# Two mixed-attention mixture-of-experts layers, then dense, pooling and dilated-attention blocks

A Trainium2 kernel in raw Bass, and a series of changes to it. Each change is traced through the code, then its result is given.

The sync engine loads weight tiles into `stage`; ScalarE and VectorE split each into a high and a low part, and TensorE forms three products per tile in PSUM. In each of the `L` layers, 64 attention units run with the `DEEP` setting; the later dilated part runs its units with `WIDE`. A unit passes from `scores` on TensorE to `mask_scores` on VectorE, `exps` on ScalarE, normalisation on VectorE, `transposes` and `mix` on TensorE, and a high and low split of the output. Semaphores such as `s_full`, `masked`, `p_exp`, `p_norm`, `pt_full` and `o_split` count units and order the engines, and drains order VectorE against itself. Between units VectorE runs 48 top-k rounds on `maskb`, which masks the last 16 units.

## The inputs

The reference program's inputs, by name, type and shape:

~~~text
x: float32 [1, 512, 1024]
w_in: float32 [2, 1024, 1892]
attn_sinks: float32 [2, 8]
c_q_norm_g: float32 [2, 256]
c_kv_norm_g: float32 [2, 128]
w_uq: float32 [2, 256, 384]
w_ukv: float32 [2, 128, 512]
w_out: float32 [2, 1024, 1024]
ln1_g: float32 [2, 1024]
ln1_b: float32 [2, 1024]
w_router: float32 [1024, 16]
router_bias: float32 [16]
w_gate: float32 [2, 16, 1024, 256]
w_up: float32 [2, 16, 1024, 256]
w_down: float32 [2, 16, 256, 1024]
ln2_g: float32 [2, 1024]
ln2_b: float32 [2, 1024]
positions_2: int32 [1, 512]
norm_gain_2: float32 [2, 6, 1024]
ffn_w_gate_2: float32 [2, 2, 1024, 2816]
ffn_w_up_2: float32 [2, 2, 1024, 2816]
ffn_w_down_2: float32 [2, 2, 2816, 1024]
pool_w_in_2: float32 [1, 1024, 1024]
pool_w_group_2: float32 [1, 4, 256, 256]
pool_scale_2: float32 [1, 1024]
pool_w_out_2: float32 [1, 1024, 1024]
kv_norm_gain_2: float32 [1024]
w_k_2: float32 [1024, 1536]
w_v_2: float32 [1024, 1536]
attn_w_q_2: float32 [1, 1024, 1536]
attn_w_o_2: float32 [1, 512, 1024]
~~~

## The kernel

This version passes the check below. Parts that the changes do not touch are left out, as marked.

~~~python
from contextlib import ExitStack
import numpy as np
import concourse.bass as bass
from concourse import mybir
F32, F32R, I32 = mybir.dt.float32, mybir.dt.float32r, mybir.dt.int32
ALU = mybir.AluOpType
ACT = mybir.ActivationFunctionType
AX = mybir.AxisListType
P, T, D, L = 128, 512, 1024, 2
KD = D // P
NT = T // P
HD = 64
ALPHA = float((2 * L) ** 0.25)
LN_EPS, RMS_EPS = 1e-5, 1e-6
TOPK = 128
E, TOKG = 16, 4
RING = 2
SLOT = 12 * P + 32
GK = 11
MASKED = -1.0e30
CAUSAL = -1.0e38
TAKEN = -3.0e38
J_ROPE, N_ROPE, J_UP, J_OUT, N_JOBS = 6, 11, 17, 18, 18 + 8 + 96
A_ROPE, A_UP, A_OUT, A_ROUTER, A_MOE, N_ACC = 6, 17, 25, 33, 34, 130
J_MOE = J_OUT + 8
UNITS = 64
UNITS_D = 64 * 1
W_FULL, W_KR, W_VA, W_VB, W_UP, W_DOWN = KD * P, KD * 64, KD * P, KD * 68, 12 * P, GK * P
TWO_PI = (6.28125, 0.0019350051879882812, 3.019916050561733e-07)
PI_BELOW = 3.1415925
def build_program(nc, a, out):
    gates_dram = nc.dram_tensor("gates_scratch", (E, T), F32, kind="Internal").ap()
    keys_dram = [nc.dram_tensor(f"keys_scratch_{n}", (P, KD * T), F32R, kind="Internal").ap() for n in ("hi", "lo")]
    with ExitStack() as ctx:
        cursor = [(nc.sbuf_base + 63) // 64 * 64]
        def sb(name, shape, dt=F32):
            size = int(np.prod(shape[1:])) * 4
            t = nc.alloc_sbuf_tensor_at(name, shape, dt, offset=cursor[0])
            cursor[0] += (size + 31) // 32 * 32
            assert cursor[0] <= nc.sbuf_usable_end, name
            return t
        def flat(t):
            return t[:, :, :].rearrange("p k t -> p (k t)")
        def one(ap, i):
            return ap[bass.ds(i, 1)].rearrange("a p n -> (a p) n")
# ... lines 46 to 96 left out
        ps = ctx.enter_context(nc.psum_tensor("ps", [P, 8, T], F32))
        STAT, RB, MB = 2, 3, 4
        sem = lambda name: ctx.enter_context(nc.semaphore(name))
# ... lines 100 to 132 left out
        JL, AL = N_JOBS // 2, N_ACC // 2
        SECOND = ["ffn0", "pool", "ffn1", "ffn2", "dilated", "ffn3"]
        PAIRS = {"f": 30, "p": 12, "d": 24}
        JS = {n: L * JL + sum(PAIRS[m[0]] for m in SECOND[:i]) for i, n in enumerate(SECOND)}
        AS = {n: L * AL + JS[n] - L * JL for n in SECOND}
        FILL = {"ffn0": 5, "pool": 6, "pool_out": 7, "ffn1": 8, "ffn2": 9, "dilated": 10, "ffn3": 11}
        NORM = {n: 6 + i for i, n in enumerate(
            ["ffn0", "ffn0_out", "pool", "pool_out", "ffn1", "ffn1_out", "ffn2", "ffn2_out",
             "dilated", "dilated_out", "ffn3", "ffn3_out"])}
        SQ = {n: 8 * (i - 6) + 32 for n, i in NORM.items()}
        X_NEW = {"ffn0": None, "pool": 0, "ffn1": 8, "ffn2": 16, "dilated": 24, "ffn3": 32}
        GAIN = {"ffn0": 0, "ffn0_out": 1, "pool": 2, "pool_out": 3, "ffn1": 4, "ffn1_out": 5, "ffn2": 6,
                "ffn2_out": 7, "dilated": 8, "dilated_out": 9, "ffn3": 10, "ffn3_out": 11, "keys": 12}
        COPIES = 12
        def units():
            for t in range(4):
                for h in range(2):
                    for qt in range(NT):
                        r, k0 = slice(64 * h, 64 * h + 64), max(qt - 1, 0)
                        yield dict(q=heads[r, t, qt * P:qt * P + P], keys=[(heads[r, 4, k0 * P:qt * P + P], 0)],
                                   W=(qt - k0 + 1) * P, mask=mask_a[:, (0 if qt else P):2 * P], scale=0.125,
                                   sink=4 * h + t, v=[va[:, b, 64 * h:64 * h + 64] for b in range(k0, qt + 1)],
                                   row=64 * h, tile=t, at=qt * P)
            for h in range(4):
                for qt in range(NT):
                    yield dict(q=qc[0:96, h, qt * P:qt * P + P], keys=[(kc[0:96, h, 0:qt * P + P], 0)],
                               W=(qt + 1) * P, mask=mask_c[:, (3 - qt) * P:T], scale=96 ** -0.5, sink=None,
                               v=[vc[:, b, 64 * h:64 * h + 64] for b in range(qt + 1)],
                               row=64 * (h % 2), tile=6 + h // 2, at=qt * P)
            for h in range(4):
                for qt in range(NT):
                    r = slice(64 * (h % 2), 64 * (h % 2) + 64)
                    yield dict(q=heads[r, 5 + h // 2, qt * P:qt * P + P], keys=[(heads[r, 7, 0:qt * P + P], 0)],
                               W=(qt + 1) * P, mask=maskb[:, qt, 0:(qt + 1) * P], scale=0.125, sink=None,
                               v=[vb[:, b, 0:64] for b in range(qt + 1)],
                               row=64 * (h % 2), tile=4 + h // 2, at=qt * P)
        def units_d():
            for h in range(2):
                r = slice(64 * h, 64 * h + 64)
                for c in range(4):
                    cols = slice(c * P, c * P + P)
                    yield dict(q=[dq[r, g, cols] for g in range(3)],
                               keys=[(dq[r, 3, :], 0), (dq[r, 4, cols], T), (dq[r, 5, cols], T + P)],
                               W=T + 2 * P, mask=c, scale=0.125, sink=None,
                               v=[dv[:, b, 64 * h:64 * h + 64] for b in range(4)]
                                 + [dv[:, c, g * P + 64 * h:g * P + 64 * h + 64] for g in (1, 2)],
                               row=64 * h, at=c * P)
        def by_class(t, ordered=False):
            return t.rearrange("p (c i) -> p c i", c=4) if ordered else t.rearrange("p (i c) -> p c i", c=4)
        def norm_tile(m):
            return (tmp, rot)[m // 2 % 2][:, m % 2, :]
        UN, UD = list(units()), list(units_d())
        IX = [(qt, h) for qt in range(1, NT) for h in range(4)]
        DEEP = dict(ring=4, scores=3, exps=2, mix=1, o_hi=2, o_lo=3, banks=(2, 3, 0, 1))
        WIDE = dict(ring=2, scores=2, exps=1, mix=0, o_hi=1, o_lo=1, banks=(2, 4))
        waited = sem("waited")
        def hold(eng, sem_, value):
            eng.wait_ge(sem_, value)
            eng.sem_inc(waited, 1)
# ... lines 192 to 194 left out
            def load(jp, s, n, src):
                sp.wait_ge(w_split, 2 * jp + s + 1)
                sp.dma_start(stage[:, s, 0:n], src).then_inc(w_landed[s], 16)
# ... lines 198 to 257 left out
                    def pair(p):
                        with sp.Fori(1, 3) as i:
                            for s in range(2):
                                load(j + p * 5 + i, s, W_FULL, one(a["d_qk"], p * 6 + 2 * i + s))
                        with sp.Fori(0, 2) as i:
                            for s in range(2):
                                load(j + p * 5 + 3 + i, s, KD * 96, one(a["d_v"], p * 4 + 2 * i + s))
# ... lines 265 to 306 left out
        def _(pe):
            def three(o, lh, ll, rh, rl_, start, stop):
                pe.matmul(o, lh, rh, start=start, stop=False)
                pe.matmul(o, lh, rl_, start=False, stop=False)
                return pe.matmul(o, ll, rh, start=False, stop=stop)
            def begin(jp, s, ap, b):
                pe.wait_ge(w_split, 2 * jp + s + 1 + RING)
                pe.wait_ge(acc_free[b], ap + 1)
            def job(jp, s, ap, b, hi, lo, K=KD, M=P, waits=None):
                begin(jp, s, ap, b)
                for k in range(K):
                    if waits is not None:
                        pe.wait_ge(waits[0], waits[1] + k + 1)
                    last = three(ps[0:M, b, :], w_hi[:, s, k * M:k * M + M], w_lo[:, s, k * M:k * M + M],
                                 hi[:, k, :], lo[:, k, :], k == 0, k == K - 1)
                last.then_inc(acc_full, 1)
            def turn(n, b, N, bank):
                pe.wait_ge(v_evacuated, n + 1)
                for t in range(NT):
                    last = pe.transpose(ps[:, bank, t * N:t * N + N], rot[0:N, b, t * P:t * P + P], ident[0:N, 0:N])
                last.then_inc(v_turned, 1)
            def stats(n, tables):
                pe.wait_ge(stat_in, n + 1)
                for i, t in enumerate(tables):
                    for q in range(NT):
                        last = pe.matmul(ps[:, STAT, 4 * i + q:4 * i + q + 1], t[:, q * P:q * P + P], ones[:, 0:1],
                                         start=True, stop=True)
                last.then_inc(stat_full, 1)
            def add_stats(n0, m, values=None):
                pe.wait_ge(sq_ready, n0 + m + 1)
                for q in range(NT):
                    at = slice(q * P, q * P + P)
                    if values is not None:
                        pe.matmul(ps[:, STAT, 0:8], values[:, m, at], pick[:, 8 * q + 32:8 * q + 40],
                                  start=m == 0 and q == 0, stop=False)
                    last = pe.matmul(ps[:, STAT, 0:8], sq[:, m % 2, at], pick[:, 8 * q:8 * q + 8],
                                     start=m == 0 and q == 0 and values is None, stop=m == KD - 1 and q == NT - 1)
                last.then_inc(sq_used, 1)
            def all_stats(n0):
                for m in range(KD):
                    add_stats(n0, m)
            def with_stats(n0, tile_job, values=None):
                for m in range(KD + 2):
                    if m < KD:
                        tile_job(m)
                    if m >= 2:
                        add_stats(n0, m - 2, values)
            def spread(n, banks):
                pe.wait_ge(rstd_ready, n + 1)
                for i, b in enumerate(banks):
                    for q in range(NT):
                        last = pe.matmul(ps[:, b, q * P:q * P + P],
                                         small[:, 4 * i + q:4 * i + q + 1].to_broadcast([P, P]), ident[:, :],
                                         start=True, stop=True)
                last.then_inc(rb_full, 1)
            def scores(un, n, F):
                b = F["banks"][n % len(F["banks"])]
                q = un["q"] if isinstance(un["q"], list) else [un["q"]]
                for i, (k, at) in enumerate(un["keys"]):
                    w = k.shape[-1]
                    last = pe.matmul(ps[:, b + at // T, at % T:at % T + w], q[i], k, start=True, stop=True)
                last.then_inc(s_full, 1)
            def transposes(un, n, c0, probs, bank, ring):
                pe.wait_ge(p_norm, c0 + n + 1)
                for i in range(un["W"] // P):
                    last = pe.transpose(ps[:, bank + i // 4, (i % 4) * P:(i % 4) * P + P], probs[:, n % ring, i * P:i * P + P],
                                        ident[:, :])
                last.then_inc(pt_full, 1)
            def mix(un, n, c0, probs_t, o):
                pe.wait_ge(pt_copied, c0 + n + 1)
                if n >= 2:
                    pe.wait_ge(o_split, c0 + n - 1)
                nb = un["W"] // P
                for i in range(nb):
                    last = pe.matmul(o, un["v"][i], probs_t[:, i * P:i * P + P], start=(i == 0), stop=(i == nb - 1))
                last.then_inc(o_full, 1)
            def attend(U, c0, F, probs, t_bank, probs_t, o_of):
                N = len(U)
                for n in range(F["scores"]):
                    scores(U[n], n, F)
                for n in range(N + F["mix"]):
                    ahead = n + F["scores"]
                    if ahead < N and F is DEEP:
                        if ahead >= 4:
                            pe.wait_ge(masked, c0 + ahead - 3)
                        scores(U[ahead], ahead, F)
                    if n < N:
                        transposes(U[n], n, c0, probs, t_bank(n), F["ring"])
                    if ahead < N and F is WIDE:
                        scores(U[ahead], ahead, F)
                    m = n - F["mix"]
                    if m >= 0:
                        mix(U[m], m, c0, probs_t(m), o_of(U[m], m))
            pe.wait_ge(consts_made, 9)
            pe.wait_ge(const_landed, 144)
            with pe.Fori(0, L) as l:
                j, c = l * JL, l * AL
                for i in range(4):
                    job(j + i // 2, i % 2, c + i // 2, i % 2, xs_hi, xs_lo, M=64 if i == 3 else P,
                        waits=(xs_ready, l * 16) if i == 0 else None)
                job(j + 2, 0, c + 2, 0, xs_hi, xs_lo)
                job(j + 2, 1, c + 2, 1, xs_hi, xs_lo, M=68)
                turn(2 * l, 0, P, 5)
                turn(2 * l + 1, 1, 68, 6)
                stats(l, [sum2, sum1])
                with pe.Fori(0, 5) as i:
                    for s in range(2):
                        job(j + 3 + i, s, c + 3 + i, s, xs_hi, xs_lo)
                spread(3 * l, [RB, MB])
                job(j + 8, 0, c + 8, 0, xs_hi, xs_lo)
                pe.wait_ge(w_split, 2 * (j + 8) + 2 + RING)
# ... lines 418 to 439 left out
                pe.wait_ge(heads_ready, l * N_ROPE + N_ROPE)
                for n, (qt, h) in enumerate(IX):
                    if n >= 2:
                        pe.wait_ge(ix_relu, l * len(IX) + n - 1)
                    r = slice(64 * (h % 2), 64 * (h % 2) + 64)
                    pe.matmul(ps[:, 2 + n % 2, 0:(qt + 1) * P], heads[r, 8 + h // 2, qt * P:qt * P + P],
                              heads[r, 10, 0:(qt + 1) * P], start=True, stop=True).then_inc(ix_full, 1)
                pe.wait_ge(ix_relu, l * len(IX) + len(IX))
                pe.wait_ge(act_copied, l * COPIES + COPIES)
                pe.wait_ge(qc_ready, l * 4 + 4)
                pe.wait_ge(kr_copied, l * 4 + 4)
                u0_ = l * UNITS
                attend(UN, u0_, DEEP, prob, lambda n: 4 + n % 2, lambda n: probt[:, n % 2, :],
                       lambda un, n: ps[un["row"]:un["row"] + 64, 6 + n % 2, 0:P])
                hold(pe, o_split, u0_ + UNITS)
                with_stats(l * 16, lambda m: job(j + 9 + m // 2, m % 2, c + 12 + (m + 1) // 2, 1 - m % 2, xs_hi, xs_lo), x)
# ... lines 456 to 463 left out
                hold(pe, logits_copied, l + 1)
                for t in range(NT):
                    last = pe.transpose(ps[:, STAT, t * E:t * E + E], gates_t[:, t * P:t * P + P], ident[0:E, 0:E])
                last.then_inc(logits_full, 1)
                jm, cm = j + J_MOE // 2, c + A_MOE // 2
                def gate_up(q, i):
                    for s in range(2):
                        job(jm + q * 12 + i, s, cm + q * 12 + i, s, xs_hi, xs_lo)
                gate_up(0, 0)
                pe.wait_ge(gates_ready, l + 1)
                for t in range(NT):
                    last = pe.transpose(ps[0:E, STAT, t * P:t * P + P], rt[:, 0, t * E:t * E + E], ident[:, :])
                last.then_inc(gt_full, 1)
# ... lines 477 to 489 left out
            def start(name):
                all_stats(SQ[name])
                spread(NORM[name], [RB])
# ... lines 493 to 558 left out
        def _(act):
            copy = lambda o, i: nc.scalar.activation(o, i, ACT.Copy)
            def split(jp, s, n, free_at=None):
                act.wait_ge(w_landed[s], 16 * jp + 16)
                if free_at is not None:
                    act.wait_ge(acc_full, free_at)
                copy(w_hi[:, s, 0:n], stage[:, s, 0:n]).then_inc(w_hi_done, 1)
            def fill(f, src=None, perm=False):
                for m in range(KD):
                    act.wait_ge(tile_ready, 8 * f + m + 1)
                    s_, d = (tmp[:, m % 2, :] if src is None else src(m)), xs_hi[:, m, :]
                    if perm:
                        s_, d = by_class(s_), by_class(d, True)
                    copy(d, s_).then_inc(xs_hi_done, 1)
            def square(n, s, t):
                act.wait_ge(sq_used, n + 1)
                nc.scalar.activation(sq[:, s:s + 1, :], t, ACT.Square).then_inc(sq_ready, 1)
            def squares_of_x(name):
                for m in range(KD):
                    if X_NEW[name] is not None:
                        act.wait_ge(x_new, X_NEW[name] + m + 1)
                    square(SQ[name] + m, m % 2, x[:, m:m + 1, :])
            def layer_norm(f, g):
                for m in range(KD):
                    act.wait_ge(tile_ready, 8 * f + m + 1)
                    for o in (x[:, m, :], xs_hi[:, m, :]):
                        last = nc.scalar.activation(o, norm_tile(m), ACT.Identity, bias=lng[:, g + 1, m:m + 1],
                                                    scale=lng[:, g, m:m + 1])
                    last.then_inc(xs_hi_done, 1)
            def rotate(c2, b, full):
                act.wait_ge(acc_full, c2 + 1)
                for h in range(4):
                    last = copy(rot[32 * h:32 * h + 32, b, :], ps[32 * (h ^ 1):32 * (h ^ 1) + 32, b, :])
                last.then_inc(rot_ready, 1)
            def exps(un, n, c0, probs, ring):
                b = n % ring
                act.wait_ge(masked, c0 + n + 1)
                if un["sink"] is not None:
                    nc.scalar.activation(col[:, b, 2:3], nsink[:, un["sink"]:un["sink"] + 1], ACT.Exp,
                                         bias=col[:, b, 0:1], scale=-1.0)
                nc.scalar.activation(probs[:, b, 0:un["W"]], probs[:, b, 0:un["W"]], ACT.Exp, bias=col[:, b, 0:1],
                                     scale=-1.0, accum_out=col[:, b, 1:2]).then_inc(p_exp, 1)
            def attend(U, c0, F, probs, probs_t, t_bank, o_of, hi_of):
                N = len(U)
                for n in range(F["exps"]):
                    exps(U[n], n, c0, probs, F["ring"])
                for n in range(N + F["o_hi"]):
                    if n + F["exps"] < N:
                        exps(U[n + F["exps"]], n + F["exps"], c0, probs, F["ring"])
                    if n < N:
                        W = U[n]["W"]
                        act.wait_ge(pt_full, c0 + n + 1)
                        if n >= 1 + F["mix"]:
                            act.wait_ge(o_full, c0 + n - F["mix"])
                        tb = t_bank(n)
                        src = ps[:, tb, 0:W] if W <= T else ps[:, tb:tb + 2, :].rearrange("p b t -> p (b t)")[:, 0:W]
                        copy(probs_t(n)[:, 0:W], src).then_inc(pt_copied, 1)
                    m = n - F["o_hi"]
                    if m >= 0:
                        act.wait_ge(o_full, c0 + m + 1)
                        copy(hi_of(U[m]), o_of(U[m], m)).then_inc(o_hi_done, 1)
            def silu_pair(jp, ap, n, s0, s1):
                split(jp + 1, 0, s0, 2 * ap + 1)
                act.wait_ge(sg_used, n + 1)
                nc.scalar.activation(sg[:, :], ps[:, 0, :], ACT.Silu).then_inc(sg_ready, 1)
                act.drain().then_inc(acc_free[0], 1)
                split(jp + 1, 1, s1, 2 * ap + 2)
# ... lines 626 to 645 left out
            with act.Fori(0, L) as l:
# ... lines 647 to 660 left out
                for s, N, o in ((0, P, va), (1, 68, vb)):
                    act.wait_ge(v_turned, 2 * l + s + 1)
                    copy(flat(o), ps[:, 5 + s, 0:NT * N]).then_inc(act_copied, 1)
                with act.Fori(0, 4) as i:
                    for s in range(2):
# ... lines 666 to 705 left out
                act.wait_ge(logits_full, l + 1)
                nc.scalar.activation(rt[:, 1, :], ps[:, STAT, 0:NT * E], ACT.Tanh, scale=0.5).then_inc(r_tanh, 1)
                act.wait_ge(gt_full, l + 1)
                copy(gates_t[:, :], ps[0:E, STAT, :]).then_inc(gt_copied, 1)
                act.preload_act_table(ACT.Silu)
                jm, cm = j + J_MOE // 2, c + A_MOE // 2
                def gate_up(q):
                    with act.Fori(0, 8) as i:
                        silu_pair(jm + q * 12 + i, cm + q * 12 + i, l * 32 + q * 8 + i, W_FULL, W_FULL)
# ... lines 715 to 768 left out
            with act.Fori(0, 4) as p:
# ... lines 770 to 773 left out
                for i in range(5):
# ... lines 775 to 779 left out
                    if i >= 1:
                        act.wait_ge(v_turned, 2 * L + p * 4 + i)
                        copy(dv[:, :, 96 * (i - 1):96 * i],
                             ps[:, 6 + (i - 1) % 2, 0:384].rearrange("p (t n) -> p t n", t=4)).then_inc(act_copied, 1)
                attend(UD, L * UNITS + p * 8, WIDE, dprob, lambda n: dprobt[:, :], lambda n: 6,
                       lambda un, n: ps[un["row"]:un["row"] + 64, n % 2, 0:P],
                       lambda un: dm_hi[un["row"]:un["row"] + 64, bass.ds(p, 1), un["at"]:un["at"] + P])
            down_squares(SQ["dilated_out"], j + 21, c + 20, 4 * P, W_FULL, yd)
            dense("ffn3", last=True)
        @block.vector
        def _(v):
            V = nc.vector
            tt, ts, stt = V.tensor_tensor, V.tensor_scalar, V.scalar_tensor_tensor
            def split(jp, s, n):
                v.wait_ge(w_hi_done, 2 * jp + s + 1)
                tt(w_lo[:, s, 0:n], stage[:, s, 0:n], w_hi[:, s, 0:n].bitcast(F32), ALU.subtract).then_inc(w_split, 1)
            def fill(f, make, src=None, perm=False):
                for m in range(KD + 1):
                    if m < KD:
                        make(m)
                    if m >= 1:
                        v.wait_ge(xs_hi_done, 8 * f + m)
                        s_, hi, lo = (tmp[:, (m - 1) % 2, :] if src is None else src(m - 1)), xs_hi[:, m - 1, :], xs_lo[:, m - 1, :]
                        if perm:
                            s_, hi, lo = (s_.rearrange("p (i c) -> p c i", c=4), hi.rearrange("p (c i) -> p c i", c=4),
                                          lo.rearrange("p (c i) -> p c i", c=4))
                        tt(lo, s_, hi.bitcast(F32), ALU.subtract).then_inc(xs_ready, 1)
            def norm_columns(n, kind, n0, half=False):
# ... lines 808 to 814 left out
                if kind == "ln":
                    ts(mean, ps[:, STAT, 4:8], 1.0 / D, None, ALU.mult)
                    v.drain()
                    tt(t[:, 0:4], mean, mean, ALU.mult)
                    v.drain()
                    stt(var[:, 0:4], ps[:, STAT, 0:4], 1.0 / D, t[:, 0:4], ALU.mult, ALU.subtract)
                    v.drain()
                    ts(var[:, 0:4], var[:, 0:4], LN_EPS, None, ALU.add)
                elif kind == "rms":
                    ts(var[:, 0:4], ps[:, STAT, 0:4], 1.0 / D, RMS_EPS, ALU.mult, ALU.add)
                else:
                    ts(var[:, 0:4], ps[:, STAT, 0:4], 1.0 / 256, RMS_EPS, ALU.mult, ALU.add)
                    ts(var[:, 4:8], ps[:, STAT, 4:8], 1.0 / 128, RMS_EPS, ALU.mult, ALU.add)
                v.drain()
                r, var, t = r[:, 0:w], var[:, 0:w], t[:, 0:w]
                ts(t.bitcast(I32), var.bitcast(I32), 1, None, ALU.logical_shift_right)
                v.drain()
                ts(r.bitcast(I32), t.bitcast(I32), -1.0, float(0x5F3759DF), ALU.mult, ALU.add)
                v.drain()
                for _ in range(3):
# ... lines 835 to 840 left out
                if half:
                    ts(r, r, 0.5, None, ALU.mult)
                if kind == "ln":
                    stt(small[:, 4:8], mean, -1.0, r, ALU.mult, ALU.mult)
                v.drain().then_inc(rstd_ready, 1)
            def norm(n, kind, n0, half=False, meanwhile=None):
                norm_columns(n, kind, n0, half)
                if meanwhile is not None:
                    meanwhile()
                hold(v, rb_full, n + 1)
# ... lines 851 to 858 left out
                        m = i - 3
                        v.wait_ge(xs_hi_done, 8 * f + m + 1)
                        tt(xs_lo[:, m, :], x[:, m, :], xs_hi[:, m, :].bitcast(F32), ALU.subtract).then_inc(xs_ready, 1)
                    v.drain()
            def rope(a2, r, b, dst, cos, sin):
                v.wait_ge(acc_full, a2 + 1)
                v.wait_ge(rot_ready, r + 1)
                tt(dst, ps[:, b:b + 1, :], cos, ALU.mult)
                tt(tmp[:, b:b + 1, :], rot[:, b:b + 1, :], sin, ALU.mult).then_inc(acc_free[b], 1)
                v.drain()
                tt(dst, dst, tmp[:, b:b + 1, :], ALU.add).then_inc(heads_ready, 1)
            def mask_scores(un, n, c0, F, probs):
                b, W, bank = n % F["ring"], un["W"], F["banks"][n % len(F["banks"])]
                if n >= F["ring"]:
                    v.wait_ge(pt_full, c0 + n - F["ring"] + 1)
                hold(v, s_full, c0 + n + 1)
                src = ps[:, bank, 0:W] if F is DEEP else ps[:, bank:bank + 2, :].rearrange("p b t -> p (b t)")[:, 0:W]
                m = un["mask"] if F is DEEP else mask_d[:, un["mask"], :]
                init = 3.0e38 if un["sink"] is None else nsink[:, un["sink"]:un["sink"] + 1]
                V.tensor_tensor_reduce(probs[:, b, 0:W], src, m, -un["scale"], init, ALU.add, ALU.min,
                                       col[:, b, 0:1]).then_inc(masked, 1)
            def attend(U, c0, F, probs, o_of, hi_of, lo_of, between=None):
                N = len(U)
                def low(m):
                    if 0 <= m < N:
                        v.wait_ge(o_hi_done, c0 + m + 1)
                        tt(lo_of(U[m]), o_of(U[m], m), hi_of(U[m]).bitcast(F32), ALU.subtract).then_inc(o_split, 1)
                for n in range(F["exps"]):
                    mask_scores(U[n], n, c0, F, probs)
                for n in range(N + F["o_lo"]):
                    b, select = n % F["ring"], None if between is None else between(n)
                    if n + F["exps"] < N:
                        mask_scores(U[n + F["exps"]], n + F["exps"], c0, F, probs)
                    if n < N:
                        if U[n]["sink"] is not None:
                            v.wait_ge(p_exp, c0 + n + 1)
                            tt(col[:, b, 1:2], col[:, b, 1:2], col[:, b, 2:3], ALU.add)
                        v.drain()
                        if U[n]["sink"] is None:
                            v.wait_ge(p_exp, c0 + n + 1)
                        V.reciprocal(col[:, b, 3:4], col[:, b, 1:2])
                    if select is not None:
                        V.max(max8[:, :], select)
                    v.drain()
                    if n < N:
                        W = U[n]["W"]
                        ts(probs[:, b, 0:W], probs[:, b, 0:W], col[:, b, 3:4], None, ALU.mult).then_inc(p_norm, 1)
                    if select is not None:
                        V.match_replace(select, max8[:, :], select, TAKEN)
                    low(n - F["o_lo"])
            def out_tile(ap, s, m, Y, add):
                v.wait_ge(acc_full, 2 * ap + s + 1)
                ym = Y[:, bass.ds(m, 1), :]
                if add:
                    tt(ym, ym, ps[:, s:s + 1, :], ALU.add).then_inc(acc_free[s], 1)
                else:
                    ts(ym, ps[:, s:s + 1, :], 1.0, None, ALU.mult).then_inc(acc_free[s], 1)
            def out_tiles(j1, c1, n_w, more, Y, add, tile=None):
                tile = tile or out_tile
                with v.Fori(0, 3) as i:
                    for s in range(2):
                        split(j1 + i, s, n_w)
                        tile(c1 + i, s, 2 * i + s, Y, add)
                if more:
                    split(j1 + 3, 0, W_FULL)
                for s in range(2):
                    tile(c1 + 3, s, 6 + s, Y, add)
            def router():
                v4 = lambda i: rt[:, i, :].rearrange("p (g e) -> p g e", e=TOKG)
                scores, biased, rank, sel = rt[:, 2, :], rt[:, 3, :], rt[:, 4, :], rt[:, 5, :]
                ts(scores, rt[:, 1, :], 0.5, 0.5, ALU.mult, ALU.add)
                v.drain()
                tt(biased.rearrange("p (t e) -> p t e", e=E), scores.rearrange("p (t e) -> p t e", e=E),
                   rbias[:, :].unsqueeze(1).to_broadcast([P, NT, E]), ALU.add)
                v.drain()
                def ranks(o, vals, g):
                    other = vals.unsqueeze(2).to_broadcast([P, g, 4, 4])
                    own = vals.unsqueeze(3).to_broadcast([P, g, 4, 4])
                    gt, eq = (pairs[:, i, 0:16 * g].rearrange("p (g j i) -> p g j i", j=4, i=4) for i in range(2))
                    tt(gt, other, own, ALU.is_gt)
                    tt(eq, other, own, ALU.is_equal)
                    v.drain()
                    tt(eq, eq, tri[:, :].rearrange("p (j i) -> p j i", j=4).unsqueeze(1).to_broadcast([P, g, 4, 4]), ALU.mult)
                    v.drain()
                    tt(gt, gt, eq, ALU.add)
                    v.drain()
                    V.tensor_reduce(o, gt, AX.X, ALU.add)
                    v.drain()
                ranks(v4(4), v4(3), 16)
                ts(sel, rank, 1.5, None, ALU.is_lt)
                v.drain()
                tt(rt[:, 6, :], biased, sel, ALU.mult)
                v.drain()
                gsum, grank = rt[:, 7, 0:16], rt[:, 7, 16:32]
                V.tensor_reduce(gsum, v4(6), AX.X, ALU.add)
                v.drain()
                ranks(grank.rearrange("p (t g) -> p t g", g=4), gsum.rearrange("p (t g) -> p t g", g=4), 4)
                ts(grank, grank, 0.5, None, ALU.is_lt)
                v.drain()
                tt(v4(5), v4(5), grank.unsqueeze(2).to_broadcast([P, 16, 4]), ALU.mult)
                v.drain()
                tt(rt[:, 6, :], scores, sel, ALU.mult)
                v.drain()
                total, inv = rt[:, 7, 32:36], rt[:, 7, 36:40]
                V.tensor_reduce(total, rt[:, 6, :].rearrange("p (t e) -> p t e", e=E), AX.X, ALU.add)
                v.drain()
                V.reciprocal(inv, total)
                v.drain()
                tt(rt[:, 0, :].rearrange("p (t e) -> p t e", e=E), rt[:, 6, :].rearrange("p (t e) -> p t e", e=E),
                   inv.unsqueeze(2).to_broadcast([P, NT, E]), ALU.mult).then_inc(gates_ready, 1)
            def hidden(ap, n, k, gate=None, last_of_gate=False):
                v.drain()
# ... lines 971 to 973 left out
                v.drain().then_inc(sg_used, 1)
                if gate is not None:
                    v.wait_ge(gb_landed, gate)
                    tt(hh[:, :], hh[:, :], gb[:, :], ALU.mult)
# ... lines 978 to 980 left out
                h3 = hh[:, :].rearrange("p (a t) -> p a t", a=1)
                ts(hs_hi[:, bass.ds(k, 1), :], h3, 1.0, None, ALU.mult)
                v.drain()
                tt(hs_lo[:, bass.ds(k, 1), :], h3, hs_hi[:, bass.ds(k, 1), :].bitcast(F32), ALU.subtract).then_inc(h_ready, 1)
# ... lines 985 to 999 left out
            with v.Fori(0, L) as l:
                j, c = l * JL, l * AL
                v.wait_ge(layer_landed, l * 48 + 48)
                ts(nsink[:, :], nsink[:, :], -1.0, None, ALU.mult)
                for i in range(3):
                    split(j + 1 + i // 2, i % 2, (W_FULL, W_KR, W_VA)[i])
# ... lines 1006 to 1037 left out
                    b = (i + 1) % 2
                    v.wait_ge(acc_full, 2 * c + 18 + i)
                    v.wait_ge(act_copied, l * COPIES + 3 + i)
                    tt(qc[64:96, i, :], ps[64:96, b, :], tabc[64:96, :], ALU.mult)
                    tt(tmp[64:96, b, :], ps[96:128, b, :], tabc[96:128, :], ALU.mult).then_inc(acc_free[b], 1)
                    v.drain()
                    tt(qc[64:96, i, :], qc[64:96, i, :], tmp[64:96, b, :], ALU.add).then_inc(qc_ready, 1)
                split(j + 9, 1, W_FULL)
                for n, (qt, h) in enumerate(IX):
                    work, src, wcol = maskb[:, qt, 0:(qt + 1) * P], rl[:, n % 2, 0:(qt + 1) * P], vb[:, qt, 64 + h:65 + h]
                    v.drain()
                    v.wait_ge(ix_relu, l * len(IX) + n + 1)
                    if h == 0:
                        ts(work, src, wcol, None, ALU.mult).then_inc(ix_used, 1)
                    else:
                        stt(work, src, wcol, work, ALU.mult, ALU.add).then_inc(ix_used, 1)
                v.drain()
                for qt in range(1, NT):
                    work = maskb[:, qt, 0:(qt + 1) * P]
                    stt(work, mask_c[:, (3 - qt) * P:T], CAUSAL / MASKED, work, ALU.mult, ALU.add)
                V.tensor_copy(maskb[:, 0, 0:P], mask_c[:, 3 * P:T])
                rounds = [maskb[:, qt, 0:(qt + 1) * P] for qt in range(1, NT) for i in range(TOPK // 8)]
                B_MASKED = 48 - DEEP["exps"]
                def between(n):
                    if n < B_MASKED:
                        return rounds[n]
                    if n == B_MASKED:
                        for work in rounds[n:]:
                            v.drain()
                            V.max(max8[:, :], work)
                            v.drain()
                            V.match_replace(work, max8[:, :], work, TAKEN)
                        v.drain()
                        for qt in range(1, NT):
                            work = maskb[:, qt, 0:(qt + 1) * P]
                            ts(work, work, TAKEN * 0.99, MASKED, ALU.is_gt, ALU.mult)
                        v.drain()
                attend(UN, l * UNITS, DEEP, prob, lambda un, n: ps[un["row"]:un["row"] + 64, 6 + n % 2, 0:P],
                       lambda un: xs_hi[un["row"]:un["row"] + 64, un["tile"], un["at"]:un["at"] + P],
                       lambda un: xs_lo[un["row"]:un["row"] + 64, un["tile"], un["at"]:un["at"] + P], between)
                for m in range(KD):
                    split(j + 10 + m // 2, m % 2, W_FULL)
                    v.wait_ge(acc_full, 2 * (c + 12) + m + 2)
                    b = 1 - m % 2
                    stt(x[:, m, :], x[:, m, :], ALPHA, ps[:, b, :], ALU.mult, ALU.add).then_inc(acc_free[b], 1)
                layer_norm(3 * l + 1, 2 * l + 1, x, l * 16)
                v.wait_ge(r_tanh, l + 1)
                router()
                ts(flat(y), flat(x), ALPHA, None, ALU.mult)
                v.drain()
                jm, cm = j + J_MOE // 2, c + A_MOE // 2
                def experts(q):
                    with v.Fori(0, 4) as e:
                        for f in range(2):
                            for s in range(2):
                                split(jm + q * 12 + 1 + 2 * e + f, s, W_FULL)
                            hidden(cm + q * 12 + 2 * e + f, l * 32 + q * 8 + 2 * e + f, 2 * e + f,
                                   gate=(l * 16 + q * 4 + e) * 16 + 16, last_of_gate=(f == 1))
# ... lines 1096 to 1105 left out
            def rms_fill(name, perm=False):
                def make(m):
                    v.drain()
                    stt(tmp[:, m % 2, :], x[:, m, :], ngain[:, GAIN[name], m:m + 1], ps[:, RB, :], ALU.mult, ALU.mult)\
                        .then_inc(tile_ready, 1)
                norm(NORM[name], "rms", SQ[name])
                fill(FILL[name], make, perm=perm)
            def residual(name, t, half, meanwhile, done=x_new):
                norm(NORM[name], "rms", SQ[name], half, meanwhile)
                for m in range(KD + 1):
                    if m < KD:
                        stt(tmp[:, m % 2, :], t[:, m, :], ngain[:, GAIN[name], m:m + 1], ps[:, RB, :], ALU.mult, ALU.mult)
                    if m >= 1:
                        tt(x[:, m - 1, :], x[:, m - 1, :], tmp[:, (m - 1) % 2, :], ALU.add).then_inc(done, 1)
                    v.drain()
            def dense(name, last=False):
                j, c, n = JS[name], AS[name], int(name[3])
                rms_fill(name)
                for g in range(2):
                    jg, c_g = j + 15 * g, c + 15 * g
                    n_g = 64 + 22 * n + GK * g
                    def gate_up(i0, i1):
                        with v.Fori(i0, i1) as i:
                            for s in range(2):
                                split(jg + 1 + i, s, W_FULL)
                            hidden(c_g + i, n_g + i, i)
                    if name == "ffn0" and g == 0:
                        angles()
                    if name == "ffn2" and g == 0:
                        keys_input()
                        gate_up(0, GK - KD)
# ... lines 1137 to 1142 left out
                    hidden(c_g + GK - 1, n_g + GK - 1, GK - 1)
                    if name == "ffn0" and g == 0:
                        v.wait_ge(tab_done, 2)
                        ts(dtab[:, 1, :], dtab[:, 1, :], dcol[:, 1:2], None, ALU.mult)
                    out_tiles(jg + 12, c_g + GK, W_DOWN, not (last and g == 1), y, g == 1)
                    if g == 0:
                        split(jg + 15, 1, W_FULL)
# ... lines 1150 to 1153 left out
            def angles():
# ... lines 1155 to 1157 left out
                v.drain()
                ts(ang, turns, dcol[:, 0:1], None, ALU.mult)
                v.drain()
                for i, shift in ((0, 0.25), (1, 0.0)):
                    ts(turns, ang, 1.0 / (2 * np.pi), shift, ALU.mult, ALU.add)
                    v.drain()
                    ts(turns, turns, 12582912.0, None, ALU.add)
                    v.drain()
                    ts(turns, turns, 12582912.0, None, ALU.subtract)
# ... lines 1167 to 1171 left out
                    if i == 0:
                        ts(o, o, float(np.pi / 2), None, ALU.add)
                        v.drain()
                    ts(o, o, PI_BELOW, -PI_BELOW, ALU.min, ALU.max).then_inc(tab_in, 1)
            def keys_input():
                for m in range(KD):
                    stt(y[:, m, :], x[:, m, :], ngain[:, GAIN["keys"], m:m + 1], ps[:, RB, :], ALU.mult, ALU.mult).then_inc(hk_ready, 1)
                for m in range(KD):
                    v.wait_ge(hk_hi_done, m + 1)
                    k = GK - KD + m
                    tt(by_class(hs_lo[:, k, :], True), by_class(y[:, m, :]), by_class(hs_hi[:, k, :], True).bitcast(F32),
                       ALU.subtract).then_inc(hk_split, 1)
# ... lines 1184 to 1214 left out
            for m in range(KD):
                split(j + 5 + m // 2, m % 2, 2 * P if m < 6 else W_FULL)
                v.wait_ge(acc_full, 2 * c + 8 + m + 1)
                v.drain()
                ts(tmp[:, m % 2, :], ps[:, m % 2, :], pgain[:, m:m + 1], None, ALU.mult).then_inc(tile_ready, 1)
                v.wait_ge(xs_hi_done, 8 * FILL["pool_out"] + m + 1)
                v.sem_inc(acc_free[m % 2], 1)
# ... lines 1222 to 1243 left out
            def back_in_order(ap, s, m, Y, add):
                v.wait_ge(acc_full, 2 * ap + s + 1)
                ts(Y[:, bass.ds(m, 1), :].rearrange("p a (i c) -> p a c i", c=4),
                   ps[:, s:s + 1, :].rearrange("p a (c i) -> p a c i", c=4), 1.0, None, ALU.mult).then_inc(acc_free[s], 1)
# ... lines 1248 to 1250 left out
def tiles(w):
    k = w.shape[0] // P
    return w.reshape(k, P, -1).transpose(1, 0, 2).reshape(P, -1)
def columns(w):
    return np.stack([tiles(w[:, i:i + P]) for i in range(0, w.shape[1], P)])
def rope_rows(rows, dim, positions):
    inv = (1.0 / (np.float32(10000.0) ** (np.arange(0, dim, 2, dtype=np.float32) / dim))).astype(np.float32)
    return positions.astype(np.float32)[None, :] * inv[rows][:, None]
# ... lines 1259 to 1289 left out
def lay_out(i):
# ... lines 1291 to 1324 left out
    F = i["ffn_w_gate_2"].shape[-1]
# ... lines 1326 to 1340 left out
def kernel(**inputs):
# ... lines 1342 to 1345 left out
    args = {n: nc.dram_tensor(f"in_{n}", v.shape, mybir.dt.from_np(v.dtype), kind="ExternalInput").ap()
            for n, v in arrays.items()}
    out = nc.dram_tensor("out_hT", (P, KD * T), F32, kind="ExternalOutput").ap()
# ... lines 1349 to 1353 left out
~~~

## The check

Each version is built for the chip and then run in the instruction-level simulator with its race detector on. The run must end, and the outputs must be finite and agree with the reference within bounds. A version can fail by a data race (a PSUM bank conflict among them), a semaphore race, a deadlock, NaN or inf, wrong values, a read of memory that it has not written, or a refusal by the build. The simulator fills memory that was never written with NaN and refuses most reads of bytes that still belong to an earlier tile.

## Change 1, to the kernel above

~~~diff
--- before.py
+++ after.py
@@ -385,15 +385,10 @@
                 for n in range(F["scores"]):
                     scores(U[n], n, F)
                 for n in range(N + F["mix"]):
-                    ahead = n + F["scores"]
-                    if ahead < N and F is DEEP:
-                        if ahead >= 4:
-                            pe.wait_ge(masked, c0 + ahead - 3)
-                        scores(U[ahead], ahead, F)
                     if n < N:
                         transposes(U[n], n, c0, probs, t_bank(n), F["ring"])
-                    if ahead < N and F is WIDE:
-                        scores(U[ahead], ahead, F)
+                    if n + F["scores"] < N:
+                        scores(U[n + F["scores"]], n + F["scores"], F)
                     m = n - F["mix"]
                     if m >= 0:
                         mix(U[m], m, c0, probs_t(m), o_of(U[m], m))
@@ -877,6 +872,15 @@
                 init = 3.0e38 if un["sink"] is None else nsink[:, un["sink"]:un["sink"] + 1]
                 V.tensor_tensor_reduce(probs[:, b, 0:W], src, m, -un["scale"], init, ALU.add, ALU.min,
                                        col[:, b, 0:1]).then_inc(masked, 1)
+            def normalise(un, n, c0, F, probs):
+                b = n % F["ring"]
+                v.wait_ge(p_exp, c0 + n + 1)
+                if un["sink"] is not None:
+                    tt(col[:, b, 1:2], col[:, b, 1:2], col[:, b, 2:3], ALU.add)
+                    v.drain()
+                V.reciprocal(col[:, b, 3:4], col[:, b, 1:2])
+                v.drain()
+                ts(probs[:, b, 0:un["W"]], probs[:, b, 0:un["W"]], col[:, b, 3:4], None, ALU.mult).then_inc(p_norm, 1)
             def attend(U, c0, F, probs, o_of, hi_of, lo_of, between=None):
                 N = len(U)
                 def low(m):
@@ -886,26 +890,16 @@
                 for n in range(F["exps"]):
                     mask_scores(U[n], n, c0, F, probs)
                 for n in range(N + F["o_lo"]):
-                    b, select = n % F["ring"], None if between is None else between(n)
+                    if F is DEEP:
+                        low(n - F["o_lo"])
                     if n + F["exps"] < N:
                         mask_scores(U[n + F["exps"]], n + F["exps"], c0, F, probs)
                     if n < N:
-                        if U[n]["sink"] is not None:
-                            v.wait_ge(p_exp, c0 + n + 1)
-                            tt(col[:, b, 1:2], col[:, b, 1:2], col[:, b, 2:3], ALU.add)
-                        v.drain()
-                        if U[n]["sink"] is None:
-                            v.wait_ge(p_exp, c0 + n + 1)
-                        V.reciprocal(col[:, b, 3:4], col[:, b, 1:2])
-                    if select is not None:
-                        V.max(max8[:, :], select)
-                    v.drain()
-                    if n < N:
-                        W = U[n]["W"]
-                        ts(probs[:, b, 0:W], probs[:, b, 0:W], col[:, b, 3:4], None, ALU.mult).then_inc(p_norm, 1)
-                    if select is not None:
-                        V.match_replace(select, max8[:, :], select, TAKEN)
-                    low(n - F["o_lo"])
+                        normalise(U[n], n, c0, F, probs)
+                    if F is WIDE:
+                        low(n - F["o_lo"])
+                    if between is not None:
+                        between(n)
             def out_tile(ap, s, m, Y, add):
                 v.wait_ge(acc_full, 2 * ap + s + 1)
                 ym = Y[:, bass.ds(m, 1), :]
@@ -923,6 +917,12 @@
                     split(j1 + 3, 0, W_FULL)
                 for s in range(2):
                     tile(c1 + 3, s, 6 + s, Y, add)
+            def topk_round(qt):
+                work = maskb[:, qt, 0:(qt + 1) * P]
+                v.drain()
+                V.max(max8[:, :], work)
+                v.drain()
+                V.match_replace(work, max8[:, :], work, TAKEN)
             def router():
                 v4 = lambda i: rt[:, i, :].rearrange("p (g e) -> p g e", e=TOKG)
                 scores, biased, rank, sel = rt[:, 2, :], rt[:, 3, :], rt[:, 4, :], rt[:, 5, :]
~~~

The change issues every `scores` call of the unit loop after `transposes` without the wait on `masked`, moves the normalisation into `normalise`, reorders `low` and `between` in the vector `attend`, and adds `topk_round`. Two things are to be checked: whether `mask_scores` has read a score bank before `scores` rewrites it, and whether all top-k rounds on `maskb` run and its mask is formed before `mask_scores` reads it.

With `DEEP`, unit n + 3 writes `banks[(n + 3) % 4]`, the bank of unit n - 1. On TensorE it stands behind `pe.wait_ge(p_norm, c0 + n + 1)`. That count comes from the `ts` in `normalise`, behind the `p_exp` wait, and `exps` follows `act.wait_ge(masked, c0 + n + 1)`. So unit n - 1 has been read. With `WIDE`, unit n + 2 reuses unit n's bank pair, which the same count covers.

`rounds` holds 48 views, 16 for each `qt` of 1, 2 and 3. For n below `B_MASKED`, 46, `between` only does `return rounds[n]`. The new loop calls `between(n)` and drops the value, and its own `V.max` and `V.match_replace` are gone. Only n = 46 issues rounds: two, both for `qt` 3.

The closing `ts` then gives 0 to taken elements and `MASKED` to all others. Query tiles 1 and 2 have no taken element, so all 256 or 384 keys, future ones included, get -1e30. That swallows the scores in fp32, and the softmax is uniform. Query tile 3 keeps 16 keys instead of 128. The values are wrong.

Verdict: it gives wrong values.

Result: the version gave wrong values.

~~~text
output 0 (1, 512, 1024): relative error 2.167e-01 (under 2e-2 is asked for); farthest at (0, 353, 762): 1.3032686710357666 for -5.275570392608643
~~~

## Change 2, to the kernel above

~~~diff
--- before.py
+++ after.py
@@ -385,15 +385,10 @@
                 for n in range(F["scores"]):
                     scores(U[n], n, F)
                 for n in range(N + F["mix"]):
-                    ahead = n + F["scores"]
-                    if ahead < N and F is DEEP:
-                        if ahead >= 4:
-                            pe.wait_ge(masked, c0 + ahead - 3)
-                        scores(U[ahead], ahead, F)
                     if n < N:
                         transposes(U[n], n, c0, probs, t_bank(n), F["ring"])
-                    if ahead < N and F is WIDE:
-                        scores(U[ahead], ahead, F)
+                    if n + F["scores"] < N:
+                        scores(U[n + F["scores"]], n + F["scores"], F)
                     m = n - F["mix"]
                     if m >= 0:
                         mix(U[m], m, c0, probs_t(m), o_of(U[m], m))
@@ -890,12 +885,10 @@
                     if n + F["exps"] < N:
                         mask_scores(U[n + F["exps"]], n + F["exps"], c0, F, probs)
                     if n < N:
+                        v.wait_ge(p_exp, c0 + n + 1)
                         if U[n]["sink"] is not None:
-                            v.wait_ge(p_exp, c0 + n + 1)
                             tt(col[:, b, 1:2], col[:, b, 1:2], col[:, b, 2:3], ALU.add)
-                        v.drain()
-                        if U[n]["sink"] is None:
-                            v.wait_ge(p_exp, c0 + n + 1)
+                            v.drain()
                         V.reciprocal(col[:, b, 3:4], col[:, b, 1:2])
                     if select is not None:
                         V.max(max8[:, :], select)
~~~

The change issues every `scores` call of the unit loop after `transposes` without the wait on `masked`, waits on `p_exp` first for every unit, and places the drain before `V.reciprocal` inside the sink branch. Two things are to be checked: whether each `V.match_replace` write to `maskb` is complete before the next `V.max` reads it, and whether `mask_scores` has read a score bank before `scores` rewrites it.

`rounds[31]` ends query tile 2 and `rounds[32]` starts query tile 3; units 0 to 31 carry a sink, unit 32 does not. In pass 31 `V.match_replace` reads `max8` after that pass's last drain. Behind it come `low(28)`, `mask_scores` of unit 34, `V.reciprocal` and the `V.max` that rewrites `max8`. Without a sink, pass 32 has no drain ahead of `V.max`.

The waits do not replace it. `s_full` 35 follows `p_norm` 32, raised by the `ts` ahead of `V.match_replace`; `pt_full` 31, `p_exp` 33 and `o_hi_done` 29 rest on earlier work. The write of `max8` races with the read. Pass 33 would also read `maskb[:, 3]` unordered after pass 32's write, one unit later. On a chip three vector instructions lie between, and the Trainium skill's "VectorE: DVE Perf Modes" reports that one intervening op removed the stale reads measured; the detector's rule is broken all the same.

The score banks hold: unit n + 3 reuses unit n - 1's bank, behind `p_norm` n + 1, which follows `masked` n + 1.

Verdict: it fails with a data race.

Result: the version failed with a data race.

~~~text
RaceCondition: Single-core race (core 0)
WRITE(max8_92) without proper synchronization with prior op READ(max8_92) which is DVE instruction #373, but this WRITE is only synchronized with DVE instructions through #372.
Prior Instruction I-11054 : DVE MatchReplace out=[dt.float32@mask_b_88_set+1024:[[2048, 128], [1, 384]]] in=[dt.float32@max8_92_set:[[8, 128], [1, 8]], dt.float32@mask_b_88_set+1024:[[2048, 128], [1, 384]]] imm_value=-3e+38 
Current Instruction I-11065 : DVE Max out=[dt.float32@max8_92_set:[[8, 128], [1, 8]]] in=[dt.float32@mask_b_88_set+1536:[[2048, 128], [1, 512]]] 
~~~

## Change 3, to the kernel above

~~~diff
--- before.py
+++ after.py
@@ -385,15 +385,10 @@
                 for n in range(F["scores"]):
                     scores(U[n], n, F)
                 for n in range(N + F["mix"]):
-                    ahead = n + F["scores"]
-                    if ahead < N and F is DEEP:
-                        if ahead >= 4:
-                            pe.wait_ge(masked, c0 + ahead - 3)
-                        scores(U[ahead], ahead, F)
                     if n < N:
                         transposes(U[n], n, c0, probs, t_bank(n), F["ring"])
-                    if ahead < N and F is WIDE:
-                        scores(U[ahead], ahead, F)
+                    if n + F["scores"] < N:
+                        scores(U[n + F["scores"]], n + F["scores"], F)
                     m = n - F["mix"]
                     if m >= 0:
                         mix(U[m], m, c0, probs_t(m), o_of(U[m], m))
@@ -890,12 +885,10 @@
                     if n + F["exps"] < N:
                         mask_scores(U[n + F["exps"]], n + F["exps"], c0, F, probs)
                     if n < N:
+                        v.wait_ge(p_exp, c0 + n + 1)
                         if U[n]["sink"] is not None:
-                            v.wait_ge(p_exp, c0 + n + 1)
                             tt(col[:, b, 1:2], col[:, b, 1:2], col[:, b, 2:3], ALU.add)
                         v.drain()
-                        if U[n]["sink"] is None:
-                            v.wait_ge(p_exp, c0 + n + 1)
                         V.reciprocal(col[:, b, 3:4], col[:, b, 1:2])
                     if select is not None:
                         V.max(max8[:, :], select)
~~~

The change issues every `scores` call of the unit loop after `transposes` without the wait on `masked`, and waits on `p_exp` at one place for every unit, ahead of the sink addition and the drain. Two things are to be checked: whether `mask_scores` has read a score bank before `scores` rewrites it, and whether each `V.match_replace` write to `maskb` is complete before the next `V.max` reads it.

With `DEEP`, `scores` of unit n + 3 writes the bank that unit n - 1 used. It follows `pe.wait_ge(p_norm, c0 + n + 1)` in `transposes`. VectorE raises that count after `v.wait_ge(p_exp, c0 + n + 1)`, and `exps` waits for `masked` at c0 + n + 1 first. So `mask_scores` has read units 0 to n. `WIDE` has two bank pairs, and unit n + 2 reuses unit n's, inside the same count. `WIDE` keeps its order, and with `DEEP` no circle forms: pass n of VectorE needs `s_full` n + 3, and `scores` of unit n + 2 needs `p_norm` n, raised in pass n - 1.

For n from 0 to 45 each pass issues one round. `V.match_replace` comes late in pass n, and pass n + 1 runs the `v.drain()` ahead of `V.reciprocal`, sink or not, before its `V.max`. The next `v.drain()` orders `max8` before `V.match_replace` reads it. At n = 46 `between` runs rounds 46 and 47 with a drain ahead of every `V.max` and `V.match_replace`, and drains on both sides of the final `ts` loop. Every round reads finished data.

Verdict: it passes the check.

Result: the version passed the check.

## Change 4, to the kernel above

~~~diff
--- before.py
+++ after.py
@@ -890,12 +890,10 @@
                     if n + F["exps"] < N:
                         mask_scores(U[n + F["exps"]], n + F["exps"], c0, F, probs)
                     if n < N:
+                        v.wait_ge(p_exp, c0 + n + 1)
                         if U[n]["sink"] is not None:
-                            v.wait_ge(p_exp, c0 + n + 1)
                             tt(col[:, b, 1:2], col[:, b, 1:2], col[:, b, 2:3], ALU.add)
-                        v.drain()
-                        if U[n]["sink"] is None:
-                            v.wait_ge(p_exp, c0 + n + 1)
+                            v.drain()
                         V.reciprocal(col[:, b, 3:4], col[:, b, 1:2])
                     if select is not None:
                         V.max(max8[:, :], select)
~~~

The change waits on `p_exp` at one place for every unit, ahead of the sink addition, and places the drain before `V.reciprocal` inside the sink branch. Two things are to be checked: whether `col[:, b, 1:2]` holds its complete sum when `V.reciprocal` reads it, and whether each `V.match_replace` write to `maskb` is complete before the next `V.max` reads it.

`exps` writes the sum through `accum_out=col[:, b, 1:2]` in the instruction that raises `p_exp`, and VectorE now waits for c0 + n + 1 before touching the column. With a sink, `tt` adds `col[:, b, 2:3]` and the drain follows before `V.reciprocal`. Without one, VectorE does not write the column. The sum is complete.

Units 0 to 31 have a sink; unit 32 has none. In pass 31 the last drain precedes the `ts`, and `V.match_replace` for `rounds[31]` then reads `max8`. Next come `low(28)`, `mask_scores` of unit 34, `V.reciprocal` and the `V.max` of pass 32, which rewrites `max8` with no drain in between. The waits reach no further: `s_full` 35 comes from `scores` issued ahead of `transposes` of unit 31, and `p_exp` 33 follows `masked` 33, from pass 30. That is a race on `max8`. Pass 33 would add one on `maskb[:, 3]`, a unit later. Three vector instructions lie between, and the Trainium skill's "VectorE: DVE Perf Modes" reports that one removed the measured stale reads; the detector's rule is broken all the same.

Verdict: it fails with a data race.

Result: the version failed with a data race.

~~~text
RaceCondition: Single-core race (core 0)
WRITE(max8_92) without proper synchronization with prior op READ(max8_92) which is DVE instruction #373, but this WRITE is only synchronized with DVE instructions through #371.
Prior Instruction I-11114 : DVE MatchReplace out=[dt.float32@mask_b_88_set+1024:[[2048, 128], [1, 384]]] in=[dt.float32@max8_92_set:[[8, 128], [1, 8]], dt.float32@mask_b_88_set+1024:[[2048, 128], [1, 384]]] imm_value=-3e+38 
Current Instruction I-11125 : DVE Max out=[dt.float32@max8_92_set:[[8, 128], [1, 8]]] in=[dt.float32@mask_b_88_set+1536:[[2048, 128], [1, 512]]] 
~~~
